# A change to a kernel

A Trainium2 kernel in raw Bass for eight cores. Each change is traced through the code before it is run; then its result is given, and at the end why.

## The inputs

From the reference program:

~~~python
D_MODEL = 1024
BATCH = 16
SEQ = 4096
DEPTH = 4
N_META = 16
HEAD_DIM = 64
N_Q_HEADS = D_MODEL // HEAD_DIM
N_KV_HEADS = N_Q_HEADS // 4
GQA_GROUP = N_Q_HEADS // N_KV_HEADS
QKV_WIDTH = (N_Q_HEADS + 2 * N_KV_HEADS) * HEAD_DIM
WINDOW = 128
BLOCK = WINDOW
ROPE_THETA = 10000.0
LRU_WIDTH = D_MODEL
LRU_BLOCKS = 4
LRU_BLOCK_W = LRU_WIDTH // LRU_BLOCKS
CONV_W = 4
LRU_C = 8.0
D_FF = 256 * (-(-(8 * D_MODEL) // (3 * 256)))
N_ATTN_LAYERS = (DEPTH + 1) // 2
N_LRU_LAYERS = DEPTH // 2
ALPHA = (2.0 * DEPTH) ** 0.25
BETA = (8.0 * DEPTH) ** -0.25
LN_EPS = 1e-5
kernel_name = 'hybrid_swa_sink_rglru_deepnorm_meta'
def setup_inputs(seed: int = 0) -> dict:
    key = jax.random.key(seed)
    ks = jax.random.split(key, 20)
    D = D_MODEL
    NA, NL = N_ATTN_LAYERS, N_LRU_LAYERS
    nrm = jax.random.normal
    x = nrm(ks[0], (BATCH, SEQ, D), jnp.float32)
    meta_tokens = nrm(ks[1], (N_META, D), jnp.float32)
    attn_w_qkv = nrm(ks[2], (NA, D, QKV_WIDTH), jnp.float32) * D ** -0.5
    attn_sinks = nrm(ks[3], (NA, N_Q_HEADS), jnp.float32)
    attn_w_o = nrm(ks[4], (NA, N_Q_HEADS * HEAD_DIM, D), jnp.float32) * (N_Q_HEADS * HEAD_DIM) ** -0.5 * BETA
    lru_w_in = nrm(ks[5], (NL, D, 2 * LRU_WIDTH), jnp.float32) * D ** -0.5
    lru_conv_w = nrm(ks[6], (NL, CONV_W, LRU_WIDTH), jnp.float32) * CONV_W ** -0.5
    lru_conv_b = 0.01 * nrm(ks[7], (NL, LRU_WIDTH), jnp.float32)
    lru_w_a = nrm(ks[8], (NL, LRU_BLOCKS, LRU_BLOCK_W, LRU_BLOCK_W), jnp.float32) * LRU_BLOCK_W ** -0.5
    lru_b_a = 0.01 * nrm(ks[9], (NL, LRU_BLOCKS, LRU_BLOCK_W), jnp.float32)
    lru_w_i = nrm(ks[10], (NL, LRU_BLOCKS, LRU_BLOCK_W, LRU_BLOCK_W), jnp.float32) * LRU_BLOCK_W ** -0.5
    lru_b_i = 0.01 * nrm(ks[11], (NL, LRU_BLOCKS, LRU_BLOCK_W), jnp.float32)
    a_c = jax.random.uniform(ks[12], (NL, LRU_WIDTH), jnp.float32, minval=0.9, maxval=0.999)
    a0 = a_c ** (1.0 / LRU_C)
    lru_lambda = jnp.log(a0) - jnp.log1p(-a0)
    lru_w_out = nrm(ks[13], (NL, LRU_WIDTH, D), jnp.float32) * LRU_WIDTH ** -0.5 * BETA
    ffn_w_gate_up = nrm(ks[14], (DEPTH, D, 2 * D_FF), jnp.float32) * D ** -0.5
    ffn_w_down = nrm(ks[15], (DEPTH, D_FF, D), jnp.float32) * D_FF ** -0.5 * BETA
    ln_mix_g = 1.0 + 0.05 * nrm(ks[16], (DEPTH, D), jnp.float32)
    ln_mix_b = 0.05 * nrm(ks[17], (DEPTH, D), jnp.float32)
    ln_ffn_g = 1.0 + 0.05 * nrm(ks[18], (DEPTH, D), jnp.float32)
    ln_ffn_b = 0.05 * nrm(ks[19], (DEPTH, D), jnp.float32)
    return {'x': x, 'meta_tokens': meta_tokens,
            'attn_w_qkv': attn_w_qkv, 'attn_sinks': attn_sinks, 'attn_w_o': attn_w_o,
            'lru_w_in': lru_w_in, 'lru_conv_w': lru_conv_w, 'lru_conv_b': lru_conv_b,
            'lru_w_a': lru_w_a, 'lru_b_a': lru_b_a, 'lru_w_i': lru_w_i, 'lru_b_i': lru_b_i,
            'lru_lambda': lru_lambda, 'lru_w_out': lru_w_out,
            'ffn_w_gate_up': ffn_w_gate_up, 'ffn_w_down': ffn_w_down,
            'ln_mix_g': ln_mix_g, 'ln_mix_b': ln_mix_b, 'ln_ffn_g': ln_ffn_g, 'ln_ffn_b': ln_ffn_b}
~~~

## The kernel

This version passes the check below. Parts that the changes do not touch are left out, as marked.

~~~python
import numpy as np
from contextlib import ExitStack
import concourse.bass as bass
import concourse.mybir as mybir
from concourse.bass_utils import run_bass_kernel_spmd
F32 = mybir.dt.float32
BF16 = mybir.dt.bfloat16
AF = mybir.ActivationFunctionType
ALU = mybir.AluOpType
TNAME = {AF.Tanh: "Tanh", AF.Exp: "Exp", AF.Ln: "Ln", AF.Sqrt: "Sqrt", AF.Gelu_apprx_tanh: "Gelu"}
D = 1024
KC = 8
DFF = 2816
FC = 22
HC = 11
NMETA = 16
DEPTH = 4
NLAY = 4
ALPHA = (2.0 * DEPTH) ** 0.25
EPS = 1e-5
OFF = 4
M0 = OFF
R0 = OFF + NMETA
CH = 512
# ... lines 25 to 30 stand in the diff
    def __init__(self, psum=False):
        self.w = None
        self.r = {}
        self.psum = psum
        self.tw = 0.0
        self.te = ""
        self.tr = {}
class Eng:
    def __init__(self, name, eng, sem):
        self.name, self.eng, self.sem, self.cnt, self.seen = name, eng, sem, 0, {}
        self.t = 0.0
        self.busy = 0.0
class DSem:
    def __init__(self, key, sem):
        self.key, self.sem, self.cnt = key, sem, 0
# ... lines 46 to 54 left out
class Buf:
    def __init__(self, t, nk):
        self.t = t
        self.res = [[Res() for _ in range(NB + 1)] for _ in range(nk)]
    def rs(self, k, c0, c1):
        return [self.res[k][u] for u in units(c0, c1)]
    def rsk(self, ks, c0, c1):
        return [self.res[k][u] for k in ks for u in units(c0, c1)]
# ... lines 63 to 66 left out
class Atom:
    __slots__ = ("en", "items", "preds", "succ", "done", "idx", "filler", "mark", "bank")
    def __init__(self, en, idx, filler):
        self.en, self.idx, self.filler = en, idx, filler
        self.items, self.preds, self.succ = [], set(), []
        self.done, self.mark, self.bank = False, None, None
class Flow:
    def __init__(self, gen):
        self.gen, self.pending, self.lw, self.lr = gen, [], {}, {}
        self.open, self.idx, self.filler = None, 0, False
        self.block, self.ended = None, False
    def new(self, en):
        at = Atom(en, self.idx, self.filler)
        self.idx += 1
        self.pending.append(at)
        return at
    def add(self, at, item):
        at.items.append(item)
        reads, writes = item[1], item[2]
        for r in reads:
            p = self.lw.get(r)
            if p is not None and not p.done and p is not at and p not in at.preds:
                at.preds.add(p)
                p.succ.append(at)
        for w in writes:
            p = self.lw.get(w)
            if p is not None and not p.done and p is not at and p not in at.preds:
                at.preds.add(p)
                p.succ.append(at)
            for p in self.lr.get(w, ()):
                if not p.done and p is not at and p not in at.preds:
                    at.preds.add(p)
                    p.succ.append(at)
        for r in reads:
            q = self.lr.setdefault(r, [])
            if len(q) > 12:
                q[:] = [x for x in q if not x.done]
            q.append(at)
        for w in writes:
            self.lw[w] = at
            self.lr[w] = []
class Sched:
    def __init__(self, nc, es):
        self.nc = nc
        self.es = es
        self.E = {}
        for n, a in [("pe", nc.tensor), ("act", nc.scalar), ("dve", nc.vector), ("pool", nc.gpsimd), ("sp", nc.sync)]:
            self.E[n] = Eng(n, a, es.enter_context(nc.semaphore("s_" + n)))
        self.nds = 0
        self.cur = None
        self.tab = -1
        self.dmat = 0.0
        self.turn = {}
    def dsem(self):
        self.nds += 1
        return DSem("d%d" % self.nds, self.es.enter_context(self.nc.semaphore("d%d" % self.nds)))
    def _deps(self, e, reads, writes):
# ... lines 124 to 139 left out
        for t in best.values():
# ... lines 141 to 144 left out
            e.eng.wait_ge(t[1], t[2])
# ... lines 146 to 155 left out
    def op(self, en, fn, reads=(), writes=(), inc=True, dur=0.7, tab=None, bank=None, glue=False):
        item = (fn, reads, writes, inc, dur, tab, None)
        f = self.cur
        if f is None:
            at = Atom(en, 0, False)
            at.items.append(item)
            self.commit(at)
            return
        at = f.open
        if not (en == "pe" and at is not None and (glue or (at.bank == bank and len(at.items) < 4))):
            at = f.new(en)
            at.bank = bank
        f.open = at if en == "pe" else None
        f.add(at, item)
    def dma(self, qn, ds, parts, reads=(), writes=(), kb=256):
        item = (parts, reads, writes, True, kb, None, ds)
        f = self.cur
        if f is None:
            at = Atom(qn, 0, False)
            at.items.append(item)
            self.commit(at)
            return
        f.open = None
        f.add(f.new(qn), item)
# ... lines 180 to 205 left out
    def estimate(self, at):
# ... lines 207 to 209 left out
        for fn, reads, writes, inc, dur, tab, ds in at.items:
            if ds is not None:
                dur = 0.06 if at.en == "sp" else 1.0
# ... lines 213 to 220 left out
    def commit(self, at):
        e = self.E[at.en] if at.en else None
        last = len(at.items) - 1
        for i, (fn, reads, writes, inc, dur, tab, ds) in enumerate(at.items):
            t = self._when(e, e.t, reads, writes)
            self._deps(e, reads, writes)
            if ds is not None:
                for dst, src in fn:
                    e.eng.dma_start(out=dst, in_=src).then_inc(ds.sem, 16)
# ... lines 230 to 257 left out
        at.done = True
        for x in at.succ:
            x.preds.discard(at)
    def fill(self, f):
        while not f.ended and len(f.pending) < WIN:
            if f.block is not None:
                if self.turn.get(f.block[0], 0) < f.block[1]:
                    return
                f.block = None
# ... lines 267 to 269 left out
            except StopIteration:
                f.ended = True
                v = None
            if v is not None:
                if v[0] == "acquire":
                    f.block = (v[1], v[2])
                elif v[0] == "release":
                    self.marker(v[1])
                    f.filler = False
                else:
                    f.filler = v[1]
# ... lines 281 to 289 stand in the diff
                for at in f.pending:
                    if at.preds:
                        continue
                    if at.mark is not None:
                        self.commit(at)
                        marked = True
                        break
                    t = self.estimate(at)
                    if best is None or t < best[0] - 1e-6:
                        best = (t, at)
            if marked:
                continue
            if best is None:
                assert all(f.ended and not f.pending for f in flows)
                return
            self.commit(best[1])
class Ring:
    def __init__(self, S, slots, scr, scr_r):
        self.S, self.slots, self.scr, self.scr_r = S, slots, scr, scr_r
        self.seq = []
        self.issued = 0
        self.used = 0
    def _issue(self):
        pid, cols, src, cast = self.seq[self.issued]
        t, r, ld, st, cd = self.slots[self.issued % len(self.slots)]
        if cast:
            self.S.dma("pool", cd, src(t), writes=[r], kb=1024)
        else:
            self.S.dma("sp", ld, [(t[:, 0:cols], self.scr[pid, :, 0:cols])], reads=[self.scr_r[pid]], writes=[r], kb=cols // 4)
        self.issued += 1
    def next(self, held=0):
        n = len(self.slots)
        while self.issued < len(self.seq) and self.issued < self.used + n - held:
            self._issue()
        pid, cols, src, cast = self.seq[self.used]
        t, r, ld, st, cd = self.slots[self.used % n]
        self.used += 1
        if cast:
            self.S.dma("sp", st, [(self.scr[pid, :, 0:cols], t[:, 0:cols])], reads=[r], writes=[self.scr_r[pid]], kb=cols // 4)
        return t, r
# ... lines 330 to 351 stand in the diff
    nc = bass.Bass("TRN2", target_bir_lowering=False, dynamic_dma_scratch_size=4096)
    dt = lambda name, shape: nc.dram_tensor(name, shape, F32, kind="ExternalInput").ap()
    hin = dt("hin", [NSEQ, D, T])
    hout = nc.dram_tensor("hout", [NSEQ, D, T], F32, kind="ExternalOutput").ap()
    prm_d = dt("prm", [128, 272])
    cst_d = dt("cst", [128, 1536])
    rope_d = dt("rope", [128, 2, T])
    wgu_d = dt("wgu", [DEPTH, FC, 128, 2048])
# ... lines 360 to 372 left out
        for cols, src in pieces:
# ... lines 374 to 376 left out
    ffn_pieces, mix_pieces = [], []
    for l in range(DEPTH):
# ... lines 379 to 387 left out
        mix_pieces.append(number(ps))
        ffn_pieces.append(number([(2048, flat(wgu_d[l, jj], 2048)) for jj in range(FC)] +
                                 [(HC * 128, flat(wdn_d[l, m, hh], HC * 128)) for m in range(KC) for hh in range(2)]))
    scr = nc.dram_tensor("wscr", [npc[0], 128, SLOT], BF16, kind="Internal").ap()
    scr_r = [Res() for _ in range(npc[0])]
    with ExitStack() as es:
# ... lines 394 to 403 stand in the diff
        mring = Ring(S, [(sb("wm%d" % i, [128, SLOT], BF16), Res(), S.dsem(), S.dsem(), S.dsem()) for i in range(3)], scr, scr_r)
        prm = sb("prm_s", [128, 272])
        prm_r = Res()
        cst = sb("cst_s", [128, 1536], BF16)
        cst_r = Res()
        ident = cst[:, 0:128]
        perm = cst[:, 128:256]
        onesD = cst[:, 256:384]
# ... lines 412 to 414 left out
        drv = sb("drv", [128, 128])
        drv_r = Res()
        sgt = sb("sgt", [128, 2, 512])
        sgt_r = [Res() for _ in range(2)]
        lnz = sb("lnz", [128, 2 * NSEQ, 512])
        lnz_r = [Res() for _ in range(2 * NSEQ)]
        lnst = sb("lnst", [128, 2, 512])
        lnst_r = [Res(), Res()]
        lnsq = sb("lnsq", [128, 4, 512], BF16)
        lnsq_r = [Res() for _ in range(4)]
        xbr = sb("xbr", [128, 4, 512], BF16)
        xbr_r = [Res() for _ in range(4)]
        kcar = sb("kcar", [128, NSEQ, 2, 2, 144], BF16)
        kcar_r = [[[Res(), Res()] for _ in range(2)] for _ in range(NSEQ)]
        vcar = sb("vcar", [128, NSEQ, 2, 2, 256], BF16)
        vcar_r = [[[Res(), Res()] for _ in range(2)] for _ in range(NSEQ)]
        etm = sb("etm", [128, 4, 512], BF16)
        etm_r = [Res() for _ in range(4)]
        hst = sb("hst", [128, NSEQ, 2, KC])
# ... lines 434 to 442 stand in the diff
            for a0, a1, o in aprev[0]:
                if a0 < c1 and a1 > c0:
                    for t in list(o.r.values()) + ([o.w] if o.w is not None else []):
                        x = r.r.get(t[0])
                        if x is None or x[2] < t[2]:
                            r.r[t[0]] = t
                    for k, v in list(o.tr.items()) + [(o.te, o.tw)]:
# ... lines 450 to 457 stand in the diff
        lnc = [0] * NSEQ
        lnk = [0] * NSEQ
        def free(ap):
            n = 1
            for x in list(ap.shape)[1:]:
                n *= x
            return n
        def mm(bk, p0, p1, n, lhsT, rhs, start, stop, reads, inc=None, glue=False, dur=None):
            S.op("pe", lambda e: e.matmul(bk[0][p0:p1, 0:n], lhsT, rhs, start=start, stop=stop),
                 reads=reads, writes=[bk[1]], inc=(stop if inc is None else inc),
                 dur=max(n / 2400.0, 0.105) if dur is None else dur, bank=bk[2], glue=glue)
        def actf(out, in_, func, reads, writes, bias=None, scale=None):
            kw = {}
            d = 0.2 + free(out) * 0.00076
            if bias is not None:
                kw["bias"] = bias
                d += 0.0 if isinstance(bias, float) else 0.1
            if scale is not None:
                kw["scale"] = scale
                d += 0.0 if isinstance(scale, float) else 0.1
            tab = TNAME.get(func)
            S.op("act", lambda e: e.activation(out, in_, func, **kw), reads=reads, writes=writes, dur=d, tab=tab)
        def tt(out, a, b, op, reads, writes, eng="dve", rate=0.00122):
            S.op(eng, lambda e: e.tensor_tensor(out, a, b, op), reads=reads, writes=writes,
                 dur=0.07 + free(out) * (rate if eng == "dve" else 0.00245))
        def stt(out, a, sc, b, op0, op1, reads, writes):
            S.op("dve", lambda e: e.scalar_tensor_tensor(out, a, sc, b, op0, op1), reads=reads, writes=writes,
                 dur=0.07 + free(out) * 0.00122)
        def tsc(out, a, s1, s2, op0, op1, reads, writes, eng="dve"):
            if op1 is None:
                S.op(eng, lambda e: e.tensor_scalar(out, a, s1, None, op0), reads=reads, writes=writes,
                     dur=0.12 + free(out) * 0.00122)
            else:
                S.op(eng, lambda e: e.tensor_scalar(out, a, s1, s2, op0, op1), reads=reads, writes=writes,
                     dur=0.12 + free(out) * 0.00127)
        def cpy(out, a, reads, writes):
            S.op("dve", lambda e: e.tensor_copy(out, a), reads=reads, writes=writes, dur=0.07 + free(out) * 0.00122)
        def pcol(i):
            return prm[:, i:i + 1]
# ... lines 497 to 509 left out
        for j in range(2):
            actf(drv[:, 32 + j * 8:40 + j * 8], prm[:, 256 + j * 8:264 + j * 8], AF.Exp, [prm_r], [drv_r])
        S.op("pool", lambda e: e.memset(etm[:, :, :], 0.0), writes=etm_r)
        for s in range(NSEQ):
            for j in range(2):
                S.op("dve", lambda e: e.memset(vcar[:, s, j, :, :], 0.0), writes=vcar_r[s][j])
                S.op("dve", lambda e: e.memset(kcar[:, s, j, :, :], 0.0), writes=kcar_r[s][j])
                S.op("dve", lambda e: e.memset(hst[:, s, j, :], 0.0), writes=hst_r[s][j])
                S.op("dve", lambda e: e.memset(chist[:, s, j, :, :], 0.0), writes=[chist_r[s][j]])
        class Stats:
            def __init__(self, st):
                self.st = st
                self.bm, self.be = st.banks[0], st.banks[1]
                self.q = []
                self.i = 0
            def produced(self, m):
# ... lines 526 to 536 stand in the diff
                    sl = self.q.pop(0)
# ... lines 538 to 545 stand in the diff
            actf(lnst[:, q, 0:n], lnst[:, q, 0:n], AF.Ln, [lnst_r[q]], [lnst_r[q]], bias=eps)
            actf(be[0][:, 0:n], lnst[:, q, 0:n], AF.Exp, [lnst_r[q]], [be[1]], scale=-0.5)
        def ln_s3(st, c0, c1, bm, br, gi, bi, k, want_hb):
            h, hb = st.h, st.hb
            n = c1 - c0
            hr = h.rs(k, c0, c1)
            hbr = hb.rs(k, c0, c1)
            q = 2 * st.s + lnk[st.s] % 2
            lnk[st.s] += 1
            tt(lnz[:, q, 0:n], h.t[:, k, c0:c1], bm[0][:, 0:n], ALU.subtract, hr + [bm[1]], [lnz_r[q]])
            tt(lnz[:, q, 0:n], lnz[:, q, 0:n], br[0][:, 0:n], ALU.mult, [lnz_r[q], br[1]], [lnz_r[q]])
            if want_hb:
                actf(hb.t[:, k, c0:c1], lnz[:, q, 0:n], AF.Identity, [lnz_r[q], prm_r], hbr,
                     bias=pcol(bi + k), scale=pcol(gi + k))
            tsc(h.t[:, k, c0:c1], lnz[:, q, 0:n], pcol(gi + k), pcol(bi + k), ALU.mult, ALU.add,
                [lnz_r[q], prm_r], hr, eng="pool")
        def ln_tail(st, gi, bi, eps, want_hb=True):
            bm, be = st.banks[0], st.banks[1]
            ln_s2(st.s, bm, be, st.c1 - st.c0, eps)
            yield None
# ... lines 566 to 575 stand in the diff
                for (c0, c1) in subs:
                    n = c1 - c0
                    bg, bu = st.bank(), st.bank()
                    for k in range(KC):
                        mm(bg, 0, 128, n, wg[:, k, :], hb.t[:, k, c0:c1], k == 0, k == KC - 1, [r] + hb.rs(k, c0, c1))
                    q = j % 2
                    actf(sgt[:, q, 0:n], bg[0][:, 0:n], AF.Tanh, [bg[1]], [sgt_r[q]], scale=0.5)
                    stt(sgt[:, q, 0:n], sgt[:, q, 0:n], 1.0, bg[0][:, 0:n], ALU.add, ALU.mult,
                        [sgt_r[q], bg[1]], [sgt_r[q]])
                    yield None
                    for k in range(KC):
                        mm(bu, 0, 128, n, wu[:, k, :], hb.t[:, k, c0:c1], k == 0, k == KC - 1, [r] + hb.rs(k, c0, c1))
                    tt(actf_b.t[:, j, c0:c1], sgt[:, q, 0:n], bu[0][:, 0:n], ALU.mult, [sgt_r[q], bu[1]],
                       actf_b.rs(j, c0, c1))
                    yield None
            acc = Stats(st)
            for m in range(KC):
                bks = {}
                for hh in range(2):
                    t, r = fring.next()
                    wd = t[:, 0:HC * 128].rearrange("p (j n) -> p j n", j=HC)
                    for (c0, c1) in subs:
                        n = c1 - c0
                        if hh == 0:
                            bks[c0] = st.bank(2, 4)
                        bk = bks[c0]
                        for jj in range(HC):
                            j = hh * HC + jj
                            mm(bk, 0, 128, n, wd[:, jj, :], actf_b.t[:, j, c0:c1], j == 0, j == FC - 1,
                               [r] + actf_b.rs(j, c0, c1), inc=(jj == HC - 1))
                        if hh == 1:
                            if m == KC - 1 and (c0, c1) == subs[-1]:
                                yield ("release", "F")
                            hr = h.rs(m, c0, c1)
                            stt(h.t[:, m, c0:c1], h.t[:, m, c0:c1], 2.0 * ALPHA, bk[0][:, 0:n], ALU.mult, ALU.add,
                                hr + [bk[1]], hr)
                            acc.produced(m)
                    if hh == 0:
# ... lines 614 to 619 stand in the diff
            subs = [(st.c0, st.c1)]
            acc = Stats(st)
            for m in range(KC):
                if m % 2 == 0:
                    t, r = mring.next()
                    wv = t[:, 0:2048].rearrange("p (k n) -> p k n", k=KC)
                for (c0, c1) in subs:
                    n = c1 - c0
                    mh = m % 2
                    bk = st.bank(2, 4)
                    for k in range(KC):
                        mm(bk, 0, 128, n, wv[:, k, mh * 128:(mh + 1) * 128], hb.t[:, k, c0:c1],
                           k == 0, k == KC - 1, [r] + hb.rs(k, c0, c1))
                    if m == KC - 1 and (c0, c1) == subs[-1]:
                        yield ("release", "M")
                    hr = h.rs(m, c0, c1)
# ... lines 636 to 643 left out
        def attention(st, l, c):
            j = l // 2
            s = st.s
            h, hb = st.h, st.hb
            small, nu = st.meta, st.nu
            CW, CE = 128 * nu, st.c1
            subs = [(st.c0, st.c1)]
            acur = []
# ... lines 652 to 666 left out
            cf, p0, ncol = st.c0, st.p0, st.c1 - st.c0
# ... lines 668 to 685 left out
            for ch in range(10):
# ... lines 687 to 690 left out
                for (c0, c1) in subs:
                    n = c1 - c0
                    bk = st.bank()
# ... lines 694 to 706 left out
            t, r = mring.next()
            wv = t[:, 0:2048].rearrange("p (k n) -> p k n", k=KC)
            for u in ([0] if small else []) + list(range(1, nu + 1)):
                ua, nt = (M0, 16) if u == 0 else (R0 + 128 * (u - 1), 128)
                bk = st.bank()
                for k in range(KC):
                    mm(bk, 0, 128, 256, hb.t[:, k, ua:ua + 128], wv[:, k, :], k == 0, k == KC - 1,
                       [r] + hb.rs(k, ua, ua + 128))
                if pend:
                    rope_b()
                if u == 0:
                    actf(vcar[0:16, s, j, 0, :], bk[0][0:16, 0:256], AF.Copy, [bk[1]], [vcar_r[s][j][0]])
                else:
                    actf(V[:, u - 1, :], bk[0][:, 0:256], AF.Copy, [bk[1]], [V_r[u - 1]])
                yield None
            if small:
# ... lines 723 to 728 stand in the diff
                    g = 2 * pair + half
                    lo, hi = 64 * half, 64 * half + 64
                    vs = slice(g * 64, (g + 1) * 64)
                    kg = [(kcar[lo:hi, s, j, pair, 0:128], kcar_r[s][j], vcar[:, s, j, 0, vs],
                           [vcar_r[s][j][0]], 16, 1 if u == 0 else None)]
                    b = u - 1
                    if b == 0 and c > 0:
                        kg.append((kcar[lo:hi, s, j, pair, 16:144], [kcar_r[s][j][1]],
                                   vcar[:, s, j, 1, vs], [vcar_r[s][j][1]], 128, 0))
                    elif b > 0:
                        kg.append((kT[lo:hi, pair, (b - 1) * 128:b * 128], [kT_r[pair][b - 1]],
                                   V[:, b - 1, vs], [V_r[b - 1]], 128, 0))
                    if u > 0:
                        kg.append((kT[lo:hi, pair, b * 128:(b + 1) * 128], [kT_r[pair][b]],
# ... lines 743 to 750 left out
            def scores(u, pair, kgs):
                ua, nq = geom(u)
                N = 4 * nq
                out = []
                for half in range(2):
                    kap, kres, vap, vres, nk, mk = kgs[half]
                    lo, hi = 64 * half, 64 * half + 64
                    qap = actm.t[lo:hi, 4 * pair:4 * pair + 4, ua:ua + nq]
                    qres = actm.rsk(range(4 * pair, 4 * pair + 4), ua, ua + nq)
                    mm(bs[half], 0, 128, N, kap, qap, True, True, kres + qres, glue=half == 1,
                       dur=0.05 if half else 0.1 + N / 2400.0)
                for half in range(2):
                    kap, kres, vap, vres, nk, mk = kgs[half]
                    if nk == 16:
                        sl = ecnt[0] % 4
                        ecnt[0] += 1
                        E_, Er = etm[:, sl, :], etm_r[sl]
                    else:
                        sl = ecnt[1] % 4
# ... lines 770 to 778 left out
            def pv(u, pair, ex, first, last):
                ua, nq = geom(u)
                N = 4 * nq
# ... lines 782 to 790 left out
            def norm(u, pair):
                ua, nq = geom(u)
                N = 4 * nq
# ... lines 794 to 801 left out
                ores = hb.rsk(range(4 * pair, 4 * pair + 4), ua, ua + nq)
                tt(hb.t[:, 4 * pair:4 * pair + 4, ua:ua + nq],
                   d3, bo[0][:, 0:N].rearrange("p (a b) -> p a b", a=4), ALU.mult,
                   [bo[1], dn_r[q]], ores)
            prev = None
            for u in ([0] if small else []) + list(range(1, nu + 1)):
                for pair in range(2):
                    kgl = keygroups(u, pair)
                    for gi_, kgs in enumerate(kgl):
                        ex = scores(u, pair, kgs)
                        if prev is not None:
                            pv(*prev)
                            if prev[4]:
                                norm(prev[0], prev[1])
                        prev = (u, pair, ex, gi_ == 0, gi_ == len(kgl) - 1)
# ... lines 817 to 823 stand in the diff
            aprev[0] = acur
            yield None
            yield from out_proj(st, l * 32, l * 32 + 8, EPS, 1.0)
        def lru(st, l, c):
            j = l // 2
            s = st.s
            h, hb = st.h, st.hb
            small, nu = st.meta, st.nu
            CW, CE = 128 * nu, st.c1
# ... lines 833 to 844 stand in the diff
                if oc % 2 == 0:
                    t, r = mring.next()
                    wv = t[:, 0:2048].rearrange("p (k n) -> p k n", k=KC)
                cc = oc % 2
                for (c0, c1) in subs:
                    n = c1 - c0
                    bk = st.bank()
                    for k in range(KC):
                        mm(bk, 0, 128, n, wv[:, k, cc * 128:(cc + 1) * 128], hb.t[:, k, c0:c1],
                           k == 0, k == KC - 1, [r] + hb.rs(k, c0, c1))
# ... lines 855 to 865 stand in the diff
            if small:
                for s2 in range(1, NSEQ):
                    cpy(chist[:, s2, j, :, 0:3], actm.t[:, 8:16, R0 - 3:R0], actm.rsk(range(8, 16), R0 - 3, R0), [chist_r[s2][j]])
            cpy(chist[:, s, j, :, 0:3], actm.t[:, 8:16, CE - 3:CE], actm.rsk(range(8, 16), CE - 3, CE), [chist_r[s][j]])
            ta, ra = mring.next()
            ti, ri = mring.next(1)
            wg = [ta[:, 0:2048].rearrange("p (n kk d) -> p n kk d", n=4, kk=2),
                  ti[:, 0:2048].rearrange("p (n kk d) -> p n kk d", n=4, kk=2)]
# ... lines 874 to 885 stand in the diff
                blk, mh = k // 2, k % 2
                br_, bi_ = st.bank(), st.bank()
                for g, bk in enumerate((br_, bi_)):
                    for kk in range(2):
# ... lines 890 to 919 stand in the diff
                    for k in range(4 * kb, 4 * kb + 4):
                        conv(k, c0, c1)
                        yield None
                    for k in range(4 * kb, 4 * kb + 4):
                        gates(k, c0, c1)
                        yield None
                    for kq in range(4):
                        actf(tm[:, 4 + kq, 0:n], tm[:, 4 + kq, 0:n], AF.Sqrt, [tm_r[4 + kq]], [tm_r[4 + kq]],
                             bias=0.25, scale=-0.25)
                    for k in range(4 * kb, 4 * kb + 4):
                        scan(k, c0, c1)
                        yield None
            aprev[0] = acur
            yield None
            yield from out_proj(st, l * 32, l * 32 + 8, EPS, 1.0)
        def load_h(st, c):
# ... lines 936 to 942 stand in the diff
                actf(hb.t[:, k, c0:c1], h.t[:, k, c0:c1], AF.Copy, h.rs(k, c0, c1), hb.rs(k, c0, c1))
                yield None
        def store_h(st, c):
# ... lines 946 to 985 stand in the diff
def _consts():
    cst = np.zeros((128, 1536), np.float32)
    cst[:, 0:128] = np.eye(128, dtype=np.float32)
    for m in range(128):
        partner = m + 32 if (m % 64) < 32 else m - 32
        cst[partner, 128 + m] = 1.0
    cst[:, 256:384] = 1.0 / D
# ... lines 993 to 1025 left out
        for tap in range(4):
# ... lines 1027 to 1069 left out
def kernel(**inp):
    x = np.asarray(inp["x"], np.float32)
    B, SEQ, _ = x.shape
    ncores = 8
    NSEQ = B // ncores
    T = NMETA + SEQ
# ... lines 1076 to 1086 left out
        hT, _ = run_layers(hT, shared, grp, NSEQ, SEQ, ncores)
# ... lines 1088 to 1092 left out
~~~

## The check

Each version is built for the chip and then run in the instruction-level simulator with its race detector on. The run must end, and the outputs must be finite and agree with the reference within bounds. A version can fail by a data race, a semaphore race, a deadlock, NaN or inf, wrong values, a read of memory that it has not written, or a refusal by the build. The simulator fills memory that was never written with NaN and refuses most reads of bytes that still belong to an earlier tile.

## Change 1, to the kernel above

~~~diff
--- before.py
+++ after.py
@@ -25,6 +25,9 @@
 NB = CH // 128
 W = R0 + CH
 SLOT = 2048
+def early(i):
+    return i % 5 in (1, 3, 4)
+NY = 5
 ORDER = [0, 4, 1, 5, 2, 6, 3, 7, 8, 12, 9, 13, 10, 14, 11, 15]
 class Res:
     __slots__ = ("w", "r", "psum", "tw", "te", "tr")
@@ -281,9 +284,11 @@
             f.open = None
             self.cur = None
     def run(self, flows):
+        flows = list(flows)
         while True:
             best = None
             marked = False
+            flows = [f for f in flows if not f.ended or any(not a.done for a in f.pending)]
             for f in flows:
                 self.fill(f)
                 f.pending = [a for a in f.pending if not a.done]
@@ -330,22 +335,23 @@
 def split(U, first):
     n = (U * 128 + NMETA + CH - 1) // CH
     sizes = [U // n] * n
-    order = list(range(1, n, 2)) + list(range((n - 1) // 2 * 2, -1, -2)) if first else (
-        list(range(0, n, 2)) + list(range(n // 2 * 2 - 1, 0, -2)))
-    for i in order[:U % n]:
+    for i in range(1, 1 + U % n):
         sizes[i] += 1
     return [(sum(sizes[:i]), sizes[i]) for i in range(n)]
 class Stream:
-    def place(self, c, block):
+    def __init__(self, s, c, block, buf, b, banks):
+        self.b = b
+        self.s, self.banks, self.bi = s, banks, 0
+        self.h, self.hb = buf
+        self.lo = 0
         self.u0, self.nu = block
         self.meta = self.s == 0 and c == 0
         self.c0 = M0 if self.meta else R0
         self.c1 = R0 + 128 * self.nu
         self.p0 = 0 if self.meta else NMETA + 128 * self.u0
-    def __init__(self, s, h, hb, banks):
-        self.s, self.h, self.hb, self.banks, self.bi = s, h, hb, banks, 0
     def bank(self, lo=0, hi=4):
         self.bi += 1
+        lo = max(lo, self.lo)
         return self.banks[lo + self.bi % (hi - lo)]
 def build(NSEQ, SEQ, layers):
     T = NMETA + SEQ
@@ -394,10 +400,7 @@
         S = Sched(nc, es)
         sb = lambda name, shape, d=F32: es.enter_context(nc.sbuf_tensor(name, shape, d))
         banks = [(es.enter_context(nc.psum_tensor("ps%d" % i, [128, 512], F32)), Res(True), i) for i in range(8)]
-        streams = []
-        for s in range(NSEQ):
-            streams.append(Stream(s, Buf(sb("h%d" % s, [128, KC, W]), KC), Buf(sb("hb%d" % s, [128, KC, W], BF16), KC),
-                                  banks[4 * s:4 * s + 4]))
+        bufs = [(Buf(sb("h%d" % i, [128, KC, W]), KC), Buf(sb("hb%d" % i, [128, KC, W], BF16), KC)) for i in range(NSEQ + 1)]
         actf_b = Buf(sb("actf", [128, FC, W], BF16), FC)
         actm = Buf(sb("actm", [128, 16, W], BF16), 16)
         fring = Ring(S, [(sb("wf%d" % i, [128, SLOT], BF16), Res(), S.dsem(), S.dsem(), S.dsem()) for i in range(5)], scr, scr_r)
@@ -434,9 +437,7 @@
         hst_r = [[[Res() for _ in range(KC)] for _ in range(2)] for _ in range(NSEQ)]
         chist = sb("chist", [128, NSEQ, 2, KC, 4], BF16)
         chist_r = [[Res() for _ in range(2)] for _ in range(NSEQ)]
-        dg = sb("dg", [128, 4, 1024], BF16)
-        dg_r = [Res() for _ in range(32)]
-        arena = sb("arena", [128, 12288])
+        arena = sb("arena", [128, max(6784, 512 * NY + 6144)])
         aprev = [[]]
         def ares(acur, c0, c1):
             r = Res()
@@ -450,8 +451,10 @@
                         r.tr[k] = max(r.tr.get(k, 0.0), v)
             acur.append((c0, c1, r))
             return r
-        ld_ds = [[S.dsem() for _ in range(KC)] for _ in range(NSEQ)]
-        st_ds = [[S.dsem() for _ in range(KC)] for _ in range(NSEQ)]
+        ld_ds = [[S.dsem() for _ in range(KC)] for _ in range(NSEQ + 1)]
+        st_ds = [[S.dsem() for _ in range(KC)] for _ in range(NSEQ + 1)]
+        pre = [(S.dsem(), Res()) for _ in range(6)]
+        pre_n = [0]
         c_ds = S.dsem()
         c2_ds = S.dsem()
         rp_ds = S.dsem()
@@ -526,11 +529,22 @@
                 h = self.st.h
                 c0, c1 = self.st.c0, self.st.c1
                 n = c1 - c0
-                sl = 2 * self.st.s + lnc[self.st.s] % 2
+                hr = h.rs(m, c0, c1)
+                z = 2 * self.st.s
+                if m < KC - 2:
+                    actf(lnz[:, z + m % 2, 0:n], h.t[:, m, c0:c1], AF.Square, hr, [lnz_r[z + m % 2]])
+                    if m % 2 == 0:
+                        return
+                sl = z + lnc[self.st.s] % 2
                 lnc[self.st.s] += 1
-                hr = h.rs(m, c0, c1)
-                actf(xbr[:, sl, 0:n], h.t[:, m, c0:c1], AF.Copy, hr, [xbr_r[sl]])
-                actf(lnsq[:, sl, 0:n], h.t[:, m, c0:c1], AF.Square, hr, [lnsq_r[sl]])
+                if m < KC - 2:
+                    tt(xbr[:, sl, 0:n], h.t[:, m - 1, c0:c1], h.t[:, m, c0:c1], ALU.add, h.rs(m - 1, c0, c1) + hr,
+                       [xbr_r[sl]], eng="pool")
+                    tt(lnsq[:, sl, 0:n], lnz[:, z, 0:n], lnz[:, z + 1, 0:n], ALU.add, [lnz_r[z], lnz_r[z + 1]],
+                       [lnsq_r[sl]], eng="pool")
+                else:
+                    actf(xbr[:, sl, 0:n], h.t[:, m, c0:c1], AF.Copy, hr, [xbr_r[sl]])
+                    actf(lnsq[:, sl, 0:n], h.t[:, m, c0:c1], AF.Square, hr, [lnsq_r[sl]])
                 self.q.append(sl)
             def flush(self, keep):
                 while len(self.q) > keep:
@@ -538,8 +552,8 @@
                     i = self.i
                     self.i = i + 1
                     n = self.st.c1 - self.st.c0
-                    mm(self.bm, 0, 128, n, onesD, xbr[:, sl, 0:n], i == 0, i == KC - 1, [xbr_r[sl], cst_r], inc=True)
-                    mm(self.be, 0, 128, n, onesD, lnsq[:, sl, 0:n], i == 0, i == KC - 1, [lnsq_r[sl], cst_r], inc=True)
+                    mm(self.bm, 0, 128, n, onesD, xbr[:, sl, 0:n], i == 0, i == KC // 2, [xbr_r[sl], cst_r], inc=True)
+                    mm(self.be, 0, 128, n, onesD, lnsq[:, sl, 0:n], i == 0, i == KC // 2, [lnsq_r[sl], cst_r], inc=True)
         def ln_s2(q, bm, be, n, eps):
             actf(lnst[:, q, 0:n], bm[0][:, 0:n], AF.Square, [bm[1]], [lnst_r[q]])
             tt(lnst[:, q, 0:n], be[0][:, 0:n], lnst[:, q, 0:n], ALU.subtract, [be[1], lnst_r[q]], [lnst_r[q]])
@@ -566,10 +580,21 @@
             for k in range(KC):
                 ln_s3(st, st.c0, st.c1, bm, be, gi, bi, k, want_hb)
                 yield None
+        def precast(l, i):
+            pid, cols, src = ffn_pieces[l][i]
+            q = pre_n[0] % len(pre)
+            pre_n[0] += 1
+            S.dma("pool", pre[q][0], [(scr[pid, :, 0:cols], ap) for t, ap in src(scr[pid])],
+                  writes=[scr_r[pid], pre[q][1]], kb=1024)
         def ffn(st, l):
             h, hb = st.h, st.hb
             subs = [(st.c0, st.c1)]
+            ahead = []
+            if st.s == NSEQ - 1 and st.u0 == 0 and l < NLAY - 1:
+                ahead = [i for i in range(FC + 2 * KC) if early(i)]
             for j in range(FC):
+                for i in ahead[len(ahead) * j // FC:len(ahead) * (j + 1) // FC]:
+                    precast(l + 1, i)
                 t, r = fring.next()
                 wg = t[:, 0:1024].rearrange("p (k n) -> p k n", k=KC)
                 wu = t[:, 1024:2048].rearrange("p (k n) -> p k n", k=KC)
@@ -614,6 +639,8 @@
                         acc.flush(0)
                     yield None
             acc.flush(0)
+            if l == NLAY - 1:
+                yield ("release", "D%d" % st.s)
             yield None
         def out_proj(st, gi, bi, eps, scale):
             h, hb = st.h, st.hb
@@ -723,6 +750,9 @@
                 for s2 in range(1, NSEQ):
                     cpy(kcar[:, s2, j, :, 0:16], kcar[:, 0, j, :, 0:16], [kcar_r[0][j][0]], [kcar_r[s2][j][0]])
                     cpy(vcar[0:16, s2, j, 0, :], vcar[0:16, 0, j, 0, :], [vcar_r[0][j][0]], [vcar_r[s2][j][0]])
+            if c > 0 and l == 0:
+                yield ("acquire", "T%d" % s, c)
+                st.lo = 0
             def keygroups(u, pair):
                 gs = []
                 for half in range(2):
@@ -817,7 +847,7 @@
                         yield None
             pv(*prev)
             norm(prev[0], prev[1])
-            if c < len(st.blocks) - 1:
+            if c < nblk - 1:
                 actf(kcar[:, s, j, :, 16:144], kT[:, :, CW - 128:CW], AF.Copy,
                      [kT_r[0][nu - 1], kT_r[1][nu - 1]], [kcar_r[s][j][1]])
                 actf(vcar[:, s, j, 1, :], V[:, nu - 1, :], AF.Copy, [V_r[nu - 1]], [vcar_r[s][j][1]])
@@ -833,12 +863,14 @@
             subs = [(st.c0, st.c1)]
             acur = []
             pb = 128 + j * 64
-            y = arena[:, 0:4096].rearrange("p (k n) -> p k n", k=KC)
-            y_r = [ares(acur, 512 * i, 512 * i + 512) for i in range(KC)]
-            yb = arena[:, 4096:5120].bitcast(BF16).rearrange("p (k n) -> p k n", k=4)
-            yb_r = [ares(acur, 4096 + 256 * i, 4352 + 256 * i) for i in range(4)]
-            tm = arena[:, 5120:12288].rearrange("p (s n) -> p s n", s=14)
-            tm_r = [ares(acur, 5120 + 512 * i, 5632 + 512 * i) for i in range(14)]
+            y = arena[:, 0:512 * NY].rearrange("p (k n) -> p k n", k=NY)
+            y_r = [ares(acur, 512 * i, 512 * i + 512) for i in range(NY)]
+            b0 = 512 * NY
+            yb = arena[:, b0:b0 + 1024].bitcast(BF16).rearrange("p (k n) -> p k n", k=4)
+            yb_r = [ares(acur, b0 + 256 * i, b0 + 256 * i + 256) for i in range(4)]
+            b1 = b0 + 1024
+            tm = arena[:, b1:b1 + 5120].rearrange("p (s n) -> p s n", s=10)
+            tm_r = [ares(acur, b1 + 512 * i, b1 + 512 * i + 512) for i in range(10)]
             fc = st.c0
             cpy(actm.t[:, 8:16, fc - 3:fc], chist[:, s, j, :, 0:3], [chist_r[s][j]], actm.rsk(range(8, 16), fc - 3, fc))
             for oc in range(16):
@@ -855,11 +887,6 @@
                     ar = actm.rs(oc, c0, c1)
                     if oc < 8:
                         actf(actm.t[:, oc, c0:c1], bk[0][:, 0:n], AF.Gelu_apprx_tanh, [bk[1]], ar)
-                        if True:
-                            for i4 in range(4):
-                                tap, k4 = i4, oc
-                                tsc(dg[:, tap, k4 * 128:(k4 + 1) * 128], ident, pcol(pb + tap * 8 + k4), None,
-                                    ALU.mult, None, [cst_r, prm_r], [dg_r[8 * tap + k4]])
                     else:
                         cpy(actm.t[:, oc, c0:c1], bk[0][:, 0:n], [bk[1]], ar)
                     yield None
@@ -874,12 +901,13 @@
             tcnt = [0]
             def conv(k, c0, c1):
                 n = c1 - c0
-                bk = st.bank()
-                for tap in range(4):
-                    mm(bk, 0, 128, n, dg[:, tap, k * 128:(k + 1) * 128], actm.t[:, 8 + k, c0 - 3 + tap:c1 - 3 + tap],
-                       tap == 0, tap == 3, [dg_r[8 * tap + k]] + actm.rs(8 + k, c0 - 3, c1))
-                actf(y[:, k, 0:n], bk[0][:, 0:n], AF.Identity, [bk[1], prm_r], [y_r[k]], bias=pcol(pb + 32 + k))
-                tsc(yb[:, k % 4, 0:n], bk[0][:, 0:n], pcol(pb + 32 + k), None, ALU.add, None, [bk[1], prm_r], [yb_r[k % 4]])
+                xr = actm.rs(8 + k, c0 - 3, c1)
+                tsc(y[:, k % NY, 0:n], actm.t[:, 8 + k, c0 - 3:c1 - 3], pcol(pb + k), pcol(pb + 32 + k), ALU.mult, ALU.add,
+                    xr + [prm_r], [y_r[k % NY]])
+                for tap in range(1, 4):
+                    stt(y[:, k % NY, 0:n], actm.t[:, 8 + k, c0 - 3 + tap:c1 - 3 + tap], pcol(pb + tap * 8 + k), y[:, k % NY, 0:n],
+                        ALU.mult, ALU.add, xr + [prm_r, y_r[k % NY]], [y_r[k % NY]])
+                actf(yb[:, k % 4, 0:n], y[:, k % NY, 0:n], AF.Copy, [y_r[k % NY]], [yb_r[k % 4]])
             def gates(k, c0, c1):
                 n = c1 - c0
                 kq = k % 4
@@ -890,30 +918,30 @@
                         yk = (2 * blk + kk) % 4
                         mm(bk, 0, 128, n, wg[g][:, blk, kk, mh * 128:(mh + 1) * 128], yb[:, yk, 0:n],
                            kk == 0, kk == 1, [ra if g == 0 else ri, yb_r[yk]])
-                TH, TI = 8 + (tcnt[0] % 2), 10 + (tcnt[0] % 2)
+                TI = 8 + (tcnt[0] % 2)
                 tcnt[0] += 1
-                actf(tm[:, TH, 0:n], br_[0][:, 0:n], AF.Tanh, [br_[1], drv_r], [tm_r[TH]],
+                actf(tm[:, kq, 0:n], br_[0][:, 0:n], AF.Tanh, [br_[1], drv_r], [tm_r[kq]],
                      bias=drv[:, 64 + j * 8 + k:64 + j * 8 + k + 1], scale=0.5)
                 actf(tm[:, TI, 0:n], bi_[0][:, 0:n], AF.Tanh, [bi_[1], drv_r], [tm_r[TI]],
                      bias=drv[:, 80 + j * 8 + k:80 + j * 8 + k + 1], scale=0.5)
-                actf(tm[:, kq, 0:n], tm[:, TH, 0:n], AF.Exp, [tm_r[TH], drv_r], [tm_r[kq]],
+                actf(tm[:, kq, 0:n], tm[:, kq, 0:n], AF.Exp, [tm_r[kq], drv_r], [tm_r[kq]],
                      bias=drv[:, j * 8 + k:j * 8 + k + 1], scale=drv[:, j * 8 + k:j * 8 + k + 1])
                 tt(tm[:, 4 + kq, 0:n], tm[:, kq, 0:n], tm[:, kq, 0:n], ALU.mult, [tm_r[kq]], [tm_r[4 + kq]], eng="pool")
-                stt(y[:, k, 0:n], tm[:, TI, 0:n], 1.0, y[:, k, 0:n], ALU.add, ALU.mult, [tm_r[TI], y_r[k]], [y_r[k]])
+                stt(y[:, k % NY, 0:n], tm[:, TI, 0:n], 1.0, y[:, k % NY, 0:n], ALU.add, ALU.mult, [tm_r[TI], y_r[k % NY]], [y_r[k % NY]])
             def scan(k, c0, c1):
                 n = c1 - c0
                 kq = k % 4
-                HS = 12 + (k % 2)
-                tt(y[:, k, 0:n], y[:, k, 0:n], tm[:, 4 + kq, 0:n], ALU.mult, [y_r[k], tm_r[4 + kq]], [y_r[k]], eng="pool")
-                S.op("dve", lambda e: e.tensor_tensor_scan(tm[:, HS, 0:n], tm[:, kq, 0:n], y[:, k, 0:n],
+                hs, hs_r = y[:, k % NY, :], y_r[k % NY]
+                tt(y[:, k % NY, 0:n], y[:, k % NY, 0:n], tm[:, 4 + kq, 0:n], ALU.mult, [y_r[k % NY], tm_r[4 + kq]], [y_r[k % NY]], eng="pool")
+                S.op("dve", lambda e: e.tensor_tensor_scan(hs[:, 0:n], tm[:, kq, 0:n], y[:, k % NY, 0:n],
                                                            hst[:, s, j, k:k + 1], ALU.mult, ALU.add),
-                     reads=[tm_r[kq], y_r[k], hst_r[s][j][k]], writes=[tm_r[HS]], dur=0.1 + n * 0.0033)
-                cpy(hst[:, s, j, k:k + 1], tm[:, HS, n - 1:n], [tm_r[HS]], [hst_r[s][j][k]])
+                     reads=[tm_r[kq], y_r[k % NY], hst_r[s][j][k]], writes=[hs_r], dur=0.1 + n * 0.0033)
+                cpy(hst[:, s, j, k:k + 1], hs[:, n - 1:n], [hs_r], [hst_r[s][j][k]])
                 if small:
                     for s2 in range(1, NSEQ):
-                        cpy(hst[:, s2, j, k:k + 1], tm[:, HS, NMETA - 1:NMETA], [tm_r[HS]], [hst_r[s2][j][k]])
-                tt(hb.t[:, k, c0:c1], tm[:, HS, 0:n], actm.t[:, k, c0:c1], ALU.mult,
-                   [tm_r[HS]] + actm.rs(k, c0, c1), hb.rs(k, c0, c1))
+                        cpy(hst[:, s2, j, k:k + 1], hs[:, NMETA - 1:NMETA], [hs_r], [hst_r[s2][j][k]])
+                tt(hb.t[:, k, c0:c1], hs[:, 0:n], actm.t[:, k, c0:c1], ALU.mult,
+                   [hs_r] + actm.rs(k, c0, c1), hb.rs(k, c0, c1))
             for (c0, c1) in sorted(subs):
                 n = c1 - c0
                 for kb in range(2):
@@ -936,7 +964,7 @@
             s, c0, c1 = st.s, st.c0, st.c1
             h, hb = st.h, st.hb
             for k in range(KC):
-                S.dma("sp", ld_ds[s][k], [(h.t[:, k, c0:c1], hin[s, k * 128:(k + 1) * 128, st.p0:st.p0 + c1 - c0])],
+                S.dma("sp", ld_ds[st.b][k], [(h.t[:, k, c0:c1], hin[s, k * 128:(k + 1) * 128, st.p0:st.p0 + c1 - c0])],
                       writes=h.rs(k, c0, c1))
             yield None
             for k in range(KC):
@@ -946,40 +974,51 @@
             s = st.s
             p0 = NMETA + 128 * st.u0
             for k in range(KC):
-                S.dma("sp", st_ds[s][k], [(hout[s, k * 128:(k + 1) * 128, p0:p0 + 128 * st.nu], st.h.t[:, k, R0:st.c1])],
+                S.dma("sp", st_ds[st.b][k], [(hout[s, k * 128:(k + 1) * 128, p0:p0 + 128 * st.nu], st.h.t[:, k, R0:st.c1])],
                       reads=st.h.rs(k, R0, st.c1))
         def tail(st, c, l):
             yield from ln_tail(st, l * 32 + 16, l * 32 + 24, 4.0 * EPS, l < NLAY - 1)
             if l == NLAY - 1:
-                yield None
+                yield ("release", "T%d" % st.s)
                 store_h(st, c)
                 yield None
-        for st in streams:
-            st.blocks = split(SEQ // 128, st.s == 0)
-        jobs = [(c, l) for c in range(len(streams[0].blocks)) for l in range(NLAY)]
+        plan = [split(SEQ // 128, q == 0) for q in range(NSEQ)]
+        nblk = len(plan[0])
         cast = lambda s, c: s == 0 and c == 0
-        for i, (c, l) in enumerate(jobs):
-            for s in range(NSEQ):
-                mring.seq += [p + (cast(s, c),) for p in mix_pieces[l]]
-                fring.seq += [p + (cast(s, c),) for p in ffn_pieces[l]]
-        def sequence(st):
-            for i, (c, l) in enumerate(jobs):
-                if l == 0:
-                    st.place(c, st.blocks[c])
-                    yield from load_h(st, c)
-                yield ("acquire", "M", NSEQ * i + st.s)
+        for c in range(nblk):
+            for l in range(NLAY):
+                for s in range(NSEQ):
+                    mring.seq += [p + (cast(s, c),) for p in mix_pieces[l]]
+                    fring.seq += [p + (cast(s, c) and not (l > 0 and early(i)),) for i, p in enumerate(ffn_pieces[l])]
+        def block(st, c, n):
+            if n > NSEQ:
+                yield ("acquire", "H", n - NSEQ)
+            yield from load_h(st, c)
+            if c > 0:
+                yield ("acquire", "D%d" % st.s, c)
+                st.lo = 2
+            for l in range(NLAY):
+                turn = NSEQ * (c * NLAY + l) + st.s
+                yield ("acquire", "M", turn)
                 if l % 2 == 0:
                     yield from attention(st, l, c)
                 else:
                     yield from lru(st, l, c)
-                yield ("acquire", "F", NSEQ * i + st.s)
+                yield ("acquire", "F", turn)
                 yield ("filler", True)
                 yield from ffn(st, l)
                 yield ("filler", False)
                 yield from tail(st, c, l)
-        S.run([Flow(sequence(st)) for st in streams])
+            yield ("release", "H")
+        flows = []
+        for c in range(nblk):
+            for s in range(NSEQ):
+                n = NSEQ * c + s
+                st = Stream(s, c, plan[s][c], bufs[n % (NSEQ + 1)], n % (NSEQ + 1), banks[4 * s:4 * s + 4])
+                flows.append(Flow(block(st, c, n)))
+        S.run(flows)
         MODEL.append(({n: (e.t, e.busy) for n, e in S.E.items()}, S.dmat))
-        for s in range(NSEQ):
+        for s in range(NSEQ + 1):
             for k in range(KC):
                 S.E["sp"].eng.wait_ge(st_ds[s][k].sem, st_ds[s][k].cnt)
     return nc
~~~

### Trace

1. Hunks in order.
 - `early`, `NY = 5`: constants.
 - `run`: drops flows that have ended and are done.
 - `split`: new block sizes.
 - `Stream`: one object per block, with `lo` as the lowest bank.
 - `bufs`: three `h`/`hb` pairs instead of two.
 - `dg` removed; arena shrinks from 12288 to 8704 floats.
 - `ld_ds`/`st_ds` per buffer; six `pre` semaphores.
 - `Stats.produced`/`flush`: five matmuls per statistic instead of eight.
 - `precast`: DRAM-to-DRAM casts of FFN weights for layer l+1.
 - Releases D, T, H and their acquires.
 - `lru`: the convolution moves from PE to DVE, `y` has 5 slots, `tm` has 10, and the scan works in place.
 - Flows become one per (block, stream).

2. Space, in bytes per partition. W = 20 + 512 = 532.
 - `h` 3×17024 = 51072; `hb` 3×8512 = 25536; sum 76608.
 - `actf` 23408 gives 100016; `actm` 17024 gives 117040.
 - Rings 20480 + 12288 give 149808.
 - `prm` 1088, `cst` 3072, `drv` 512 and `sgt` 4096 give 158576.
 - `lnz` 8192, `lnst` 4096, `lnsq` 4096 and `xbr` 4096 give 179056.
 - `kcar` 2304, `vcar` 4096, `etm` 4096, `hst` 128 and `chist` 256 give 189936.
 - The arena at 34816 gives 224752.

 The Trainium skill gives 224 KiB active, 229376 bytes. The kernel asks for a 4096-byte DMA scratch, which leaves about 225,100. The version before took 221744, already above the default 208 KiB, so the reduced scratch is honoured. The spare is about 350 bytes. Lines 412 to 414 are hidden and sit among views of `cst`; a new tile there would count, but the diff does not alter them. On the printed lines it fits.

3. `split(32, ...)`: n = (4096+16+511)//512 = 9, sizes are 3 with entries 1 to 5 raised to 4, and 5·4 + 4·3 = 32. Block 0 with meta spans columns 4 to 404; a block of 4 ends at 532 = W. In bounds.

4. Statistics. For m = 0, 2, 4 the square goes to `lnz[z]` and the call returns. For m = 1, 3, 5 the square goes to `lnz[z+1]`, and Pool adds the pair into `xbr` and `lnsq`. m = 6, 7 go singly. Entries: 3 + 2 = 5, indices 0 to 4; `i == KC // 2` stops at 4. Does `h[m-1]` still hold its value at m? Row m−1 is not rewritten until `ln_s3`. Pool operands are all SBUF, which is allowed. `lnz` is shared with `ln_s3` of the same stream under the same `lnz_r`, so the order is tracked.

5. Convolution. `tsc` writes `y[k % NY]` from tap 0 with weight `pcol(pb + k)` and bias `pcol(pb + 32 + k)`; three `stt` add taps 1 to 3 with the columns the removed `dg` used. The first write covers 0:n, so nothing unwritten is read. kb = 0 uses slots 0 to 3; kb = 1 uses 4, 0, 1, 2. Does k = 5 overwrite slot 0 before k = 0's scan result is consumed? `hs_r` is `y_r[0]`, and the `hb` product reads it before the next `tsc` in that flow; the flow adds reader predecessors. The `hst` copies read it too. Closed.

6. The scan writes over its own second data input at identical addresses, with one element per step. The two-port overlap hazard in the Trainium skill concerns a single-source copy split across both ports with a shifted overlap. Here both tensor inputs are occupied and the overlap is exact.

7. `tm` slots: tanh in kq, exponential in place, square in 4+kq, TI in 8 or 9. All below 10, and b1 + 5120 = 3584 + 5120 = 8704, exactly the arena's end.

8. Precast. Indices with i % 5 in {1,3,4} below 38: 21 up to 34, plus 36, so 22, one per j. They run in stream 1, c = 0, layers 0 to 2. Could the load of such a piece be issued first? The ring looks at most five ahead. Stream 1's layer l has 38 pieces, so the first layer l+1 load is issued near piece 34, after all 22 precasts. A load in the same flow gets a predecessor through `scr_r[pid]`. A load in stream 0's flow follows the release of F, the same handover that already orders ring slots. The source is fp32, the destination bf16, on the Pool queue, where the Trainium skill allows casts.

9. `pre` semaphores. Reuse at q after six precasts writes `pre[q][1]` again, so Pool waits for the earlier full count before issuing. An SP wait for an old count is met only by completed transfers. No shared in-flight count.

10. Turns. D and T are released once per block per stream, and block c acquires count c: for c = 1, one release. M turns run (c, l, s), matching the order of `mring.seq`. Block 3 needs H ≥ 1 and D1 ≥ 1, both produced by c = 0 blocks, whose turns come earlier. T is acquired while holding M, but the tail that releases T needs neither M nor F. No cycle.

11. Buffer reuse. Block n takes the buffer of n−3 after n−2 H releases. Might block 1 release H before block 0? Block 1's last FFN starts only after block 0's F release, and block 0's tail is a short ready chain competing with an entire FFN and tail. Once the stores are committed, the `h.rs` resources make the load wait for them. For n = 4, blocks 0 and 2 alone are unlikely to supply the count, since block 2's F turns follow block 1's. Closed in practice, by schedule rather than by a strict line.

12. Banks. A tail reads banks 0 and 1 of its stream while the next block of that stream starts QKV. `st.lo = 2` confines `bank()` to 2 and 3 until T, and D makes the down-projection finish first. T is released after the last `ln_s3`. The open part is rotary code in hidden lines: with two banks, a chunk's bank is rewritten sooner, which is harmless if `rope_b` works from SBUF copies. Those lines do not print the answer; a premature overwrite would give wrong values only for c > 0.

13. State carried between blocks (`kcar`, `vcar`, `hst`, `chist`) is written before the M release in `out_proj`, and read by the next block after its M acquire. `nblk` exists before `S.run`. The final waits cover all three buffers.

14. Forecast: no fault follows from the printed lines. The riskiest new access is the next block's QKV matmuls beside the previous block's tail, closed by `lo = max(lo, self.lo)` and the T acquire. The remaining doubt is two-bank rotation in hidden rotary code, then the margin of about 350 bytes. A pass is expected.

Verdict before the run: it passes the check (chance of passing: 73 in 100).

### Result

The version passed the check. It also gave the right result on a Trainium2 chip.

## Why change 1 passed

A near version failed with a semaphore race:

~~~text
SemaphoreRace: SP (I-105) increments semaphore 129:d25 from 16 to 32 and is not ordered after Activation (I-116)'s wait for it >= 16, which can be met by SP (I-87) (incremented it to 16) and also by this update: on hardware the wait may pass after either.
~~~

From that version to this one:

~~~diff
--- before.py
+++ after.py
@@ -340,5 +340,6 @@
     return [(sum(sizes[:i]), sizes[i]) for i in range(n)]
 class Stream:
-    def __init__(self, s, c, block, buf, banks):
+    def __init__(self, s, c, block, buf, b, banks):
+        self.b = b
         self.s, self.banks, self.bi = s, banks, 0
         self.h, self.hb = buf
@@ -451,6 +452,6 @@
             acur.append((c0, c1, r))
             return r
-        ld_ds = [[S.dsem() for _ in range(KC)] for _ in range(NSEQ)]
-        st_ds = [[S.dsem() for _ in range(KC)] for _ in range(NSEQ)]
+        ld_ds = [[S.dsem() for _ in range(KC)] for _ in range(NSEQ + 1)]
+        st_ds = [[S.dsem() for _ in range(KC)] for _ in range(NSEQ + 1)]
         pre = [(S.dsem(), Res()) for _ in range(6)]
         pre_n = [0]
@@ -964,5 +965,5 @@
             h, hb = st.h, st.hb
             for k in range(KC):
-                S.dma("sp", ld_ds[s][k], [(h.t[:, k, c0:c1], hin[s, k * 128:(k + 1) * 128, st.p0:st.p0 + c1 - c0])],
+                S.dma("sp", ld_ds[st.b][k], [(h.t[:, k, c0:c1], hin[s, k * 128:(k + 1) * 128, st.p0:st.p0 + c1 - c0])],
                       writes=h.rs(k, c0, c1))
             yield None
@@ -974,5 +975,5 @@
             p0 = NMETA + 128 * st.u0
             for k in range(KC):
-                S.dma("sp", st_ds[s][k], [(hout[s, k * 128:(k + 1) * 128, p0:p0 + 128 * st.nu], st.h.t[:, k, R0:st.c1])],
+                S.dma("sp", st_ds[st.b][k], [(hout[s, k * 128:(k + 1) * 128, p0:p0 + 128 * st.nu], st.h.t[:, k, R0:st.c1])],
                       reads=st.h.rs(k, R0, st.c1))
         def tail(st, c, l):
@@ -1014,9 +1015,9 @@
             for s in range(NSEQ):
                 n = NSEQ * c + s
-                st = Stream(s, c, plan[s][c], bufs[n % (NSEQ + 1)], banks[4 * s:4 * s + 4])
+                st = Stream(s, c, plan[s][c], bufs[n % (NSEQ + 1)], n % (NSEQ + 1), banks[4 * s:4 * s + 4])
                 flows.append(Flow(block(st, c, n)))
         S.run(flows)
         MODEL.append(({n: (e.t, e.busy) for n, e in S.E.items()}, S.dmat))
-        for s in range(NSEQ):
+        for s in range(NSEQ + 1):
             for k in range(KC):
                 S.E["sp"].eng.wait_ge(st_ds[s][k].sem, st_ds[s][k].cnt)
~~~

The easiest place to break was the new load-ahead. Block n = 2 (c = 1, s = 0) gets the fresh third buffer, and `if n > NSEQ` does not hold it back, so its loads may be issued while block 0's first loads are still awaited.

In the near version both blocks use `ld_ds[s][k]` with s = 0. Nothing orders the second increment after the first wait or after the increment that this wait counts, because block 2 writes another buffer. The message fits: SP raises d25 from 16 to 32, unordered with Activation's wait for 16. Five `fring` slots and three `mring` slots take 24 semaphores on the printed lines, so d25 is `ld_ds[0][0]`. That I-87 is block 0's load, I-105 block 2's and I-116 the `AF.Copy` into `hb` is likely.

Here `ld_ds[st.b][k]` gives block 2 index 2. Index 0 returns with block 3, whose load carries `writes=h.rs(k, c0, c1)` on buffer 0, rows which block 0's copies, already past their wait, have read. The rule is in the message, and the Trainium skill's DMA page says it as well: one semaphore per in-flight slot, not one per stream.

The trace in hindsight. The forecast was right, but no step closed the risk that the near version shows. Step 1 names "`ld_ds`/`st_ds` per buffer", step 9 tests only the `pre` semaphores, and step 13 looks only at the final waits. Step 11's remark that `h.rs` makes the load wait comes nearest.

The 224752 bytes, nine blocks, 22 precasts and the arena's 8704 recount exactly.

Step 2 left `cst` neighbours open, and step 12 rested on left-out `rope_b` lines; the pass settles both for this build. Step 11's "by schedule rather than by a strict line" is settled only for the schedule built here; another one is not run.

To carry over. When a rotation of buffers is deepened so that a load can start while an earlier one is still awaited, check that each DMA semaphore is indexed by the buffer, so that its next increment is ordered after the last wait on it, or after the increments which that wait counted, by that buffer's own dependencies.
